# A change to a kernel

A Trainium2 kernel in raw Bass. Each change is traced through the code before it is run; then its result is given, and at the end why.

## The inputs

From the reference program:

~~~python
D_MODEL = 1024
BATCH = 1
SEQ = 1024
DEPTH = 1
CHUNK = 64
N_META = 16
Q_BLOCK = 128
NEG_INF = -1e30
RMS_EPS = 1e-6
ROPE_BASE = 10000.0
MLA_HEADS = 8
MLA_Q_LORA = 256
MLA_KV_LORA = 128
MLA_NOPE = 64
MLA_ROPE = 32
MLA_V = 64
DSA_HEADS = 8
DSA_HEAD_DIM = 64
IDX_HEADS = 8
IDX_DIM = 64
K_SEL_MAX = 256
REL_BUCKETS = 32
REL_MAX_DIST = 128
N_GROUPS = 4
EXPERTS_PER_GROUP = 8
N_EXPERTS = N_GROUPS * EXPERTS_PER_GROUP
TOP_K_EXPERTS = 2
D_EXPERT = 256
MOE_BLOCK = 128
IN_SPLITS = (
    MLA_Q_LORA,
    MLA_KV_LORA,
    MLA_ROPE,
    DSA_HEADS * DSA_HEAD_DIM,
    DSA_HEADS * DSA_HEAD_DIM,
    DSA_HEADS * DSA_HEAD_DIM,
    IDX_HEADS * IDX_DIM,
    IDX_DIM,
    IDX_HEADS,
    D_MODEL,
    D_MODEL,
)
IN_COLS = (MLA_Q_LORA + MLA_KV_LORA + MLA_ROPE + 3 * DSA_HEADS * DSA_HEAD_DIM
           + IDX_HEADS * IDX_DIM + IDX_DIM + IDX_HEADS + 2 * D_MODEL)
kernel_name = "hybrid_mla_dsa_hmoe_chunk_causal"
_drawn_inputs = setup_inputs
def setup_inputs(seed: int = 0) -> dict:
    key = jax.random.key(seed)
    ks = jax.random.split(key, 24)
    f32 = jnp.float32
    nrm = lambda k, shape, fan: jax.random.normal(k, shape, f32) * (fan ** -0.5)
    gain = lambda k, shape: 1.0 + 0.05 * jax.random.normal(k, shape, f32)
    H_A_OUT = MLA_HEADS * MLA_V
    H_B_OUT = DSA_HEADS * DSA_HEAD_DIM
    return {
        "x": jax.random.normal(ks[0], (BATCH, SEQ, D_MODEL), f32),
        "meta_tokens": jax.random.normal(ks[1], (N_META, D_MODEL), f32),
        "norm_mix_g": gain(ks[2], (DEPTH, D_MODEL)),
        "w_in": nrm(ks[3], (DEPTH, D_MODEL, IN_COLS), D_MODEL),
        "mla_cq_norm_g": gain(ks[4], (DEPTH, MLA_Q_LORA)),
        "mla_ckv_norm_g": gain(ks[5], (DEPTH, MLA_KV_LORA)),
        "w_mla_uq": nrm(ks[6], (DEPTH, MLA_Q_LORA, MLA_HEADS * (MLA_NOPE + MLA_ROPE)), MLA_Q_LORA),
        "w_mla_ukv": nrm(ks[7], (DEPTH, MLA_KV_LORA, MLA_HEADS * (MLA_NOPE + MLA_V)), MLA_KV_LORA),
        "w_branch_a": nrm(ks[8], (DEPTH, H_A_OUT, D_MODEL), H_A_OUT),
        "w_branch_b": nrm(ks[9], (DEPTH, H_B_OUT, D_MODEL), H_B_OUT),
        "w_out": nrm(ks[10], (DEPTH, D_MODEL, D_MODEL), D_MODEL),
        "rel_bias": 0.5 * jax.random.normal(ks[11], (REL_BUCKETS, DSA_HEADS), f32),
        "norm_ffn_g": gain(ks[12], (DEPTH, D_MODEL)),
        "w_router_group": nrm(ks[13], (DEPTH, D_MODEL, N_GROUPS), D_MODEL),
        "b_router_group": 0.01 * jax.random.normal(ks[14], (DEPTH, N_GROUPS), f32),
        "w_router_expert": nrm(ks[15], (DEPTH, D_MODEL, N_EXPERTS), D_MODEL),
        "b_router_expert": 0.01 * jax.random.normal(ks[16], (DEPTH, N_EXPERTS), f32),
        "w_exp_gate": nrm(ks[17], (DEPTH, N_EXPERTS, D_MODEL, D_EXPERT), D_MODEL),
        "w_exp_up": nrm(ks[18], (DEPTH, N_EXPERTS, D_MODEL, D_EXPERT), D_MODEL),
        "w_exp_down": nrm(ks[19], (DEPTH, N_EXPERTS, D_EXPERT, D_MODEL), D_EXPERT),
        "norm_final_g": gain(ks[20], (D_MODEL,)),
    }
def setup_inputs(seed=0):
    import zlib
    import numpy as np
    out = dict(_drawn_inputs(seed))
    spreads = {}
    factors = {'mla_cq_norm_g': 3.721,
     'mla_ckv_norm_g': 3.914,
     'b_router_group': 13.826,
     'b_router_expert': 13.754,
     'rel_bias': 3.605}
    for name, (base, spread) in spreads.items():
        noise = np.random.default_rng([zlib.crc32(name.encode()), seed]).standard_normal(out[name].shape)
        drawn = base * np.exp(spread * noise) if base else spread * noise
        out[name] = __import__('jax').numpy.asarray(drawn.astype(out[name].dtype))
    for name, factor in factors.items():
        out[name] = (out[name] * factor).astype(out[name].dtype)
    return out
~~~

## The kernel

This version passes the check below. Parts that the changes do not touch are left out, as marked.

~~~python
from contextlib import ExitStack
import numpy as np
import concourse.bass as bass
from concourse import mybir
ALU = mybir.AluOpType
# ... lines 6 to 11 stand in the diff
D = 1024
T = 1024
META = 16
L = META + T
KT = D // P
NB = T // P
EPS = 1e-6
NEG = -1e30
QL, KVL, ROPE, NOPE, VD = 256, 128, 32, 64, 64
H = 8
HD = 64
QKD = NOPE + ROPE
KSEL = 256
NG, EPG, NE, FE = 4, 8, 32, 256
BUCKETS, MAXD = 32, 128
C_LR, C_QB, C_KB, C_VB, C_QI, C_KI, C_WI, C_GA, C_GB = 0, 416, 928, 1440, 1952, 2464, 2528, 2536, 3560
LR = QL + KVL + ROPE
WID = [META + P * (i + 1) for i in range(NB)]
OFF = [sum(WID[:i]) for i in range(NB + 1)]
THIRD = [(0, 347), (347, 694), (694, L)]
REL = L + P
OVF = 15
NBLK = NE + OVF + 1
# ... lines 35 to 49 left out
    for at, table in ((K_COS, np.cos(ang)), (K_SIN, np.sin(ang))):
# ... lines 51 to 63 left out
def hybrid_layer(nc, a, out):
    ctx = ExitStack()
    with ctx:
        base = (nc.sbuf_base if isinstance(nc.sbuf_base, int) else nc.sbuf_base()) + 31 & ~31
        def at(name, shape, dt, off):
            return nc.alloc_sbuf_tensor_at(name, shape, dt, offset=base + off)
        in_use = []
        def sem(name):
            in_use.append(nc.alloc_semaphore(name=name))
            return in_use[-1]
# ... lines 74 to 76 left out
                def _(pool):
                    numbers = sorted(s.num for s in in_use)
                    while numbers:
                        run = 1
                        while run < len(numbers) and numbers[run] == numbers[0] + run:
                            run += 1
                        pool.sem_clear(range(numbers[0], numbers[0] + run))
                        numbers = numbers[run:]
# ... lines 85 to 89 left out
        ps = ctx.enter_context(nc.psum_tensor("ps", [P, 8, 512], F32))
        flat = ps[:, :, :].rearrange("p b n -> p (b n)")
# ... lines 92 to 96 left out
        def keep(name, cols, dt=F32):
# ... lines 98 to 102 left out
        R_H, R_Q, R_K, R_V = 12288, 12288 + 33280, 12288 + 33280 + 32768, 12288 + 2 * 33280 + 32768
        R_M = R_V + 18432
        R_S = R_M + 9472
        R_W = R_S + 18944
        R_X = R_W + 33280
# ... lines 108 to 121 left out
        cnt = keep("cnt", NB)
        cand = keep("cand", NB, I32)
# ... lines 124 to 126 left out
        need = keep("need", NB)
# ... lines 128 to 134 left out
        ident = con[:, K_ID:K_ID + P]
        hT = at("hT", [P, KT, L], F32, R_H)
# ... lines 137 to 139 left out
        mask = at("mask", [P, OFF[NB]], BF16, R_M)
        score = at("score", [P, OFF[NB]], F32, R_S)
        wslot = [at(f"wslot{k}", [P, KT, 512], F32, R_W + 16384 * k) for k in range(2)]
# ... lines 143 to 148 left out
        relf = at("relf", [H, REL], F32, R_M)
        s_con, s_gain, s_x, s_sq, s_nh, s_var, s_rstd, s_xn, s_tr, s_hT, s_cb = map(
            sem, ["s_con", "s_gain", "s_x", "s_sq", "s_nh", "s_var", "s_rstd", "s_xn", "s_tr", "s_hT", "s_cb"])
        s_wqi, s_wki, s_rel, s_relp, s_relc, s_reld = map(
            sem, ["s_wqi", "s_wki", "s_rel", "s_relp", "s_relc", "s_reld"])
        s_xs = [s_x] + [sem(f"s_x{k}") for k in range(1, 4)]
        rows = [P] * NB + [META]
        cols = [META + P * b for b in range(NB)] + [0]
        w_in = a["w_in"][0].rearrange("(k p) c -> p k c", p=P)
        with block() as blk:
            @blk.sync
            def _(sp):
                for b in range(9):
                    if b >= 4:
                        sp.wait_ge(s_xn, b - 3)
                    src = a["x"][0, P * b:P * (b + 1), :] if b < NB else a["meta_tokens"]
                    sp.dma_start(xb[b % 4][0:rows[b], :], src).then_inc(s_xs[b % 4], 16)
# ... lines 166 to 168 left out
                                     allow_slow_non_contiguous=True).then_inc(s_gain, 16)
                        sp.dma_start(gcq[:, :], a["mla_cq_norm_g"][0].rearrange("(k p) -> p k", p=P),
                                     allow_slow_non_contiguous=True).then_inc(s_gain, 16)
                        sp.dma_start(gckv[:, :], a["mla_ckv_norm_g"][0].rearrange("(k p) -> p k", p=P),
                                     allow_slow_non_contiguous=True).then_inc(s_gain, 16)
                    if b == 4:
# ... lines 175 to 182 stand in the diff
            def _(act):
                for b in range(9):
                    act.wait_ge(s_xs[b % 4], 16 * (b // 4 + 1))
                    if b:
                        act.wait_ge(s_sq, b)
                    act.activation(sqj[0:rows[b], :], xb[b % 4][0:rows[b], :], ACT.Square,
                                   accum_out=ss[0:rows[b], b:b + 1]).then_inc(s_sq, 1)
            @blk.gpsimd
            def _(pool):
                pool.memset(nhalf[:, :], -0.5).then_inc(s_nh, 1)
                pool.wait_ge(s_nh, 1)
                for b in range(9):
                    r = rows[b]
                    pool.wait_ge(s_sq, b + 1)
                    pool.tensor_scalar(var[0:r, b:b + 1], ss[0:r, b:b + 1], 1.0 / D, EPS,
                                       ALU.mult, ALU.add).then_inc(s_var, 1)
                    pool.wait_ge(s_var, b + 1)
                    pool.tensor_tensor(rstd[0:r, b:b + 1], var[0:r, b:b + 1], nhalf[0:r, b:b + 1],
                                       ALU.pow).then_inc(s_rstd, 1)
            @blk.vector
            def _(dve):
                def evac(b):
                    r = rows[b]
                    for half in range(2):
                        dve.wait_ge(s_tr, 2 * b + half + 1)
                        src = ps[:, (2 * b + half) % 4, :].rearrange("p (k n) -> p k n", k=4)[:, :, 0:r]
# ... lines 209 to 213 left out
                dve.tensor_copy(identb[:, :], ident).then_inc(s_cb, 1)
# ... lines 215 to 228 left out
                dve.tensor_copy(relf[:, :], flat[0:H, 4 * 512:4 * 512 + REL]).then_inc(s_relc, 1)
            @blk.tensor
            def _(pe):
                pe.wait_ge(s_con, 16)
                for b in range(9):
                    r = rows[b]
                    pe.wait_ge(s_xn, b + 1)
                    for half in range(2):
# ... lines 237 to 239 left out
                        for k in range(4):
                            c = P * (4 * half + k)
                            mm = pe.transpose(ps[:, n % 4, P * k:P * k + r], xn[b % 2][0:r, c:c + P],
                                              ident[0:r, 0:r])
                        mm.then_inc(s_tr, 1)
                pe.wait_ge(s_rel, 32)
                for c in range(0, REL, 512):
# ... lines 247 to 266 stand in the diff
            def _(pe):
                pe.wait_ge(s_hT, 18)
# ... lines 269 to 310 stand in the diff
                        act.wait_ge(s_sc, n - 1)
                    o = 3 * (n % 2) * 512
# ... lines 313 to 319 stand in the diff
                for n, (i, h) in enumerate(steps):
                    dve.wait_ge(s_re, n + 1)
                    dst = score[:, OFF[i]:OFF[i + 1]]
                    w = wi[:, H * i + h:H * i + h + 1]
# ... lines 324 to 345 stand in the diff
            def _(sp):
                for n, (g, t, part) in enumerate(gate_jobs):
                    sp.wait_ge(s_ge, n + 1)
                    sp.dma_start(gates_d[4 * g + t, :, 512 * part:512 * (part + 1)],
                                 stage[n % 4][:, :]).then_inc(s_gds[n % 4], 16)
                    if n in (7, 15):
                        gg = 2 + (n - 7) // 8
                        sp.dma_start(wslot[gg % 2][:, :, :],
                                     w_in[:, :, gate_cols[gg]:gate_cols[gg] + 512]).then_inc(s_gws[gg - 2], 16)
                    if n == 23:
                        sp.dma_start(wslot[0][:, :, 0:LR], w_in[:, :, 0:LR]).then_inc(s_lrw, 16)
# ... lines 357 to 361 left out
            def _(pe):
                for n, (g, t, part) in enumerate(gate_jobs):
                    if n == 0 or n == 8:
                        pe.wait_ge(s_g01, 32)
# ... lines 366 to 369 left out
                    for k in range(KT):
                        mm = pe.matmul(ps[:, n % 8, :], wslot[g % 2][:, k, P * t:P * (t + 1)],
                                       hT[:, k, META + 512 * part:META + 512 * (part + 1)],
                                       start=(k == 0), stop=(k == KT - 1))
                    mm.then_inc(s_gj, 1)
            @blk.scalar
            def _(act):
                for n in range(len(gate_jobs)):
                    act.wait_ge(s_gj, n + 1)
                    if n >= 4:
                        act.wait_ge(s_gds[n % 4], 16 * (n // 4))
                    act.activation(stage[n % 4][:, :], ps[:, n % 8, :], ACT.Sigmoid).then_inc(s_ge, 1)
                for k in range(4):
# ... lines 383 to 400 stand in the diff
                dve.wait_ge(s_tk, k + 1)
                dve.tensor_scalar(cand[:, first:NB], rej[:, first:NB], 1 << 30, None,
                                  ALU.bitwise_xor).then_inc(s_tk, 1)
                k += 2
                per = nsel + 4
# ... lines 406 to 412 stand in the diff
                    dve.wait_ge(s_tk, it * per + (k + nsel + 1))
                    dve.tensor_scalar(bitf[:, :], bitf[:, :], 0.5, None, ALU.mult).then_inc(s_tk, 1)
                    dve.wait_ge(s_tk, it * per + (k + nsel + 2))
                    dve.tensor_copy(biti[:, :], bitf[:, :]).then_inc(s_tk, 1)
                    dve.wait_ge(s_tk, it * per + (k + nsel + 3))
                    dve.scalar_tensor_tensor(cand[:, first:NB], cand[:, first:NB], biti[:, 0:1],
                                             rej[:, first:NB], ALU.bitwise_xor,
# ... lines 420 to 461 stand in the diff
            sem, ["s_qp", "s_qn", "s_qt", "s_qea", "s_qed", "s_kv", "s_kva", "s_kvd", "s_c4"])
        kv_jobs = [("k", h, n) for h in range(H) for n in range(3)] + [("v", t, 0) for t in range(9)]
        cosv = con[:, K_COS:K_COS + 144].rearrange("p (b f) -> p b f", b=9)
        sinv = con[:, K_SIN:K_SIN + 144].rearrange("p (b f) -> p b f", b=9)
        scale_a = float((NOPE + ROPE) ** -0.5)
        with block() as blk:
            @blk.tensor
            def _(pe):
                def transposes(b):
# ... lines 471 to 475 left out
                    for k in range(0 if b < NB else 2, 3):
                        pe.transpose(ps[:, 2 + b % 2, P * k:P * k + r], lrn[b % 2][0:r, P * k:P * (k + 1)],
                                     ident[0:r, 0:r])
                    pe.transpose(ps[0:96, 2 + b % 2, 384:384 + r], krx[b % 2][0:r, :],
                                 ident[0:r, 0:r]).then_inc(s_lt, 1)
                pe.wait_ge(s_lrw, 16)
                for b in range(9):
# ... lines 483 to 485 left out
                    for k in range(KT):
                        mm = pe.matmul(ps[0:r, b % 2, 0:LR], hT[:, k, cols[b]:cols[b] + r],
# ... lines 488 to 518 left out
                for n, (kind, i, part) in enumerate(kv_jobs):
# ... lines 520 to 524 left out
                    bank = ps[:, 4 + n % 4, :]
                    if kind == "k":
                        lo, hi = THIRD[part]
# ... lines 528 to 534 left out
            def rope_rows(act, b):
# ... lines 536 to 538 left out
                src = ps[NOPE:QKD, 2 + b % 2, 384:384 + r].unsqueeze(1).to_broadcast([ROPE, H, r])
                act.copy(KTa[NOPE:QKD, :, cols[b]:cols[b] + r], src).then_inc(s_ka, 1)
            def q_out(dve, b):
                dve.wait_ge(s_qt, b + 1)
                src = ps[0:QKD, 2 * (b % 2) + 1, :].rearrange("p (h n) -> p h n", h=4)
                dve.tensor_scalar(QTa[0:QKD, 4:8, P * b:P * (b + 1)], src, scale_a, None,
                                  ALU.mult).then_inc(s_qed, 1)
            def kv_copy(eng, n, done):
                kind, i, part = kv_jobs[n]
                eng.wait_ge(s_kv, n + 1)
                bank = ps[:, 4 + n % 4, :]
                copy = eng.copy if n % 2 == 0 else eng.tensor_copy
                if kind == "k":
                    lo, hi = THIRD[part]
                    copy(KTa[0:NOPE, i, lo:hi], bank[0:NOPE, 0:hi - lo]).then_inc(done, 1)
                else:
                    r = min(P, L - P * i)
                    copy(Va[0:r, i, :], bank[0:r, :]).then_inc(done, 1)
            @blk.scalar
            def _(act):
                for b in range(9):
                    r = rows[b]
                    act.wait_ge(s_lr, b + 1)
                    bank = ps[0:r, b % 2, :]
                    if b:
                        act.wait_ge(s_lsq, 2 * b)
                    if b < NB:
                        act.activation(lrj[0:r, 0:QL], bank[:, 0:QL], ACT.Square,
                                       accum_out=ss[0:r, 2 * b:2 * b + 1]).then_inc(s_lsq, 1)
                    else:
                        act.copy(ss[0:r, 2 * b:2 * b + 1], con[0:r, 0:1]).then_inc(s_lsq, 1)
                    act.activation(lrj[0:r, QL:QL + KVL], bank[:, QL:QL + KVL], ACT.Square,
                                   accum_out=ss[0:r, 2 * b + 1:2 * b + 2]).then_inc(s_lsq, 1)
# ... lines 572 to 574 left out
                for b in range(NB):
                    act.wait_ge(s_qt, b + 1)
                    src = ps[0:QKD, 2 * (b % 2), :].rearrange("p (h n) -> p h n", h=4)
                    act.mul(QTa[0:QKD, 0:4, P * b:P * (b + 1)], src, scale_a).then_inc(s_qea, 1)
# ... lines 579 to 581 left out
            def _(pool):
                for b in range(9):
                    r = rows[b]
                    pool.wait_ge(s_lsq, 2 * (b + 1))
                    for k, n in enumerate((QL, KVL)):
                        pool.tensor_scalar(var[0:r, 2 * b + k:2 * b + k + 1], ss[0:r, 2 * b + k:2 * b + k + 1],
                                           1.0 / n, EPS, ALU.mult, ALU.add).then_inc(s_lv, 1)
                    pool.wait_ge(s_lv, 2 * (b + 1))
                    pool.tensor_tensor(rstd[0:r, 2 * b:2 * b + 2], var[0:r, 2 * b:2 * b + 2],
                                       nhalf[0:r, 2 * b:2 * b + 2], ALU.pow).then_inc(s_lrs, 1)
# ... lines 592 to 678 left out
        def attention(tag, q_of, k_of, v, o_out, sparse, tbias, loads):
            (s_qk, s_mx, s_ml, s_ex, s_t, s_ea, s_ed, s_pv, s_rc, s_on, s_z) = map(
                sem, [tag + x for x in ("qk", "mx", "ml", "ex", "t", "ea", "ed", "pv", "rc", "on", "z")])
            s_tb = [sem(f"{tag}tb{h}") for h in range(H)] if sparse else None
            def copied(eng, k):
                eng.wait_ge(s_ea, k // 2 + 1)
                if k:
                    eng.wait_ge(s_ed, (k + 1) // 2)
            with block() as blk:
                @blk.sync
                def _(sp):
                    if sparse:
                        for h in range(H):
                            src = bass.AP(tensor=rel_d.tensor, offset=h * P * REL + P - 1,
                                          ap=[[REL - 1, P], [1, L]])
                            sp.dma_start(tbias[:, h, :], src).then_inc(s_tb[h], 16)
                    for dst, src, done, pairs in loads:
                        if pairs:
                            sp.wait_ge(s_qk, 2 * NB * pairs)
                        sp.dma_start(dst, src).then_inc(done, 16)
                @blk.tensor
                def _(pe):
                    def qk(n):
# ... lines 702 to 705 left out
                        for c in range(0, w, 512):
# ... lines 707 to 712 left out
                            else:
                                lo = max(c, w - 64)
# ... lines 715 to 722 left out
                    def turn(k):
                        kind, n, g = turns[k]
# ... lines 725 to 730 left out
                        bank = ps[:, 5 + k % 2, :]
# ... lines 732 to 761 left out
                def copies(eng, n, parity, late=False):
                    mine = range(of_step[n], of_step[n + 1])
                    for k in mine[2:] if late else mine[:2]:
                        if k % 2 != parity:
                            continue
                        kind, m, g = turns[k]
                        eng.wait_ge(s_t, k + 1)
                        copy = eng.copy if parity == 0 else eng.tensor_copy
                        bank = ps[:, 5 + k % 2, :]
                        if kind == "p":
                            if m >= 2:
                                eng.wait_ge(s_pv, m - 1)
# ... lines 774 to 781 left out
                def _(act):
                    def exp(n):
# ... lines 784 to 790 left out
                        src = sbias[n % 2][:, 0:w] if sparse else flat[:, o:o + w]
                        act.activation(pexp[n % 2][:, 0:w], src, ACT.Exp, bias=negm[:, n % 4:n % 4 + 1],
                                       scale=1.0, accum_out=den[:, n % 4:n % 4 + 1]).then_inc(s_ex, 1)
# ... lines 794 to 801 left out
                def _(dve):
                    def row_max(n):
# ... lines 804 to 821 left out
                        else:
                            dve.tensor_reduce(negm[:, n % 4:n % 4 + 1], flat[:, o:o + w], AX.X, ALU.max,
# ... lines 824 to 839 left out
                        dve.memset(pexp[k][:, :], 0.0).then_inc(s_z, 1)
                    row_max(0)
                    for n in range(NST + 2):
                        if n + 1 < NST:
                            row_max(n + 1)
                        copies(dve, n, 1)
# ... lines 846 to 872 stand in the diff
                            r = min(P, L - P * t)
                            mm = pe.matmul(bank[0:r, :], hT[:, k, P * t:P * t + r], bslot[0][:, k, :],
                                           start=(k == 0), stop=(k == KT - 1))
                        else:
                            lo, hi = THIRD[part] if kind == "k" else (META + 512 * part, META + 512 * (part + 1))
# ... lines 878 to 908 stand in the diff
        tbias = at("tbias", [P, H, L], F32, R_H)
        wbr = [at(f"wbr{k}", [P, 4, D], F32, (R_Q + 16384, R_K + 16640)[k]) for k in range(2)]
        s_wb = sem("s_wb")
        attention("b_", lambda j, i, u: QbT[64 * u:64 * u + 64, j, P * i:P * (i + 1)],
                  lambda j, u, c, m: KbT[64 * u:64 * u + 64, j, c:c + m], Vb, ObT, True, tbias,
                  [(wbr[k][:, :, :], a[name][0].rearrange("(k p) c -> p k c", p=P), s_wb, 0)
                   for k, name in enumerate(("w_branch_a", "w_branch_b"))])
        with block() as blk:
            @blk.gpsimd
            def _(pool):
                pool.wait_ge(s_wb, 32)
        recycle()
        wo = [at(f"wo{k}", [P, KT, 512], F32, (R_V, R_W + 16384)[k]) for k in range(2)]
        yT = at("yT", [P, KT, T], F32, R_H)
        gt = [at(f"gt{k}", [P, 2, 512], F32, R_X + 4096 * k) for k in range(2)]
        ytmp = [at(f"ytmp{k}", [P, 2, 512], F32, R_X + 8192 + 4096 * k) for k in range(2)]
        s_wo, s_gt, s_bp, s_y1, s_y2, s_y3 = map(
            sem, ["s_wo", "s_gt", "s_bp", "s_y1", "s_y2", "s_y3"])
        s_gts = [s_gt, sem("s_gt1")]
        with block() as blk:
            @blk.sync
            def _(sp):
                for n in range(16):
                    m, part = n // 2, n % 2
                    if n >= 2:
                        sp.wait_ge(s_y2, n - 1)
                    for br in range(2):
                        sp.dma_start(gt[n % 2][:, br, :], gates_d[8 * br + m, :, 512 * part:512 * (part + 1)]
                                     ).then_inc(s_gts[n % 2], 16)
                    if n == 1:
                        for k in range(2):
                            sp.dma_start(wo[k][:, :, :], a["w_out"][0].rearrange("(k p) c -> p k c", p=P)
                                         [:, :, 512 * k:512 * (k + 1)]).then_inc(s_wo, 16)
            @blk.tensor
            def _(pe):
                for n in range(16):
                    m, part = n // 2, n % 2
                    if n >= 4:
                        pe.wait_ge(s_y2, n - 3)
                    for br, src in enumerate((OaT, ObT)):
                        for k in range(4):
                            mm = pe.matmul(ps[:, 2 * (n % 4) + br, :], wbr[br][:, k, P * m:P * (m + 1)],
                                           src[:, k, 512 * part:512 * (part + 1)],
                                           start=(k == 0), stop=(k == 3))
                    mm.then_inc(s_bp, 1)
            @blk.vector
            def _(dve):
                for n in range(16):
                    m, part = n // 2, n % 2
# ... lines 958 to 967 left out
            def _(pool):
                for n in range(16):
                    m, part = n // 2, n % 2
                    pool.wait_ge(s_y1, n + 1)
                    pool.wait_ge(s_y2, n + 1)
                    pool.tensor_tensor(yT[:, m, 512 * part:512 * (part + 1)], ytmp[n % 2][:, 0, :],
                                       ytmp[n % 2][:, 1, :], ALU.add).then_inc(s_y3, 1)
# ... lines 975 to 981 left out
        s_gf, s_wr, s_xr, s_op, s_h1, s_s2, s_v2, s_r2, s_x2, s_xo, s_t2, s_t2a, s_t2d, s_rp, s_rl, s_rb = map(
            sem, ["s_gf", "s_wr", "s_xr", "s_op", "s_h1", "s_s2", "s_v2", "s_r2", "s_x2", "s_xo", "s_t2",
                  "s_t2a", "s_t2d", "s_rp", "s_rl", "s_rb"])
        s_xrs, s_xos = [s_xr, sem("s_xr1")], [s_xo, sem("s_xo1")]
        with block() as blk:
# ... lines 987 to 1045 left out
            def _(act):
                def turn(b):
# ... lines 1048 to 1050 left out
                    act.copy(x2T[b % 2][:, 0:4, :], ps[:, 4, :].rearrange("p (k n) -> p k n", k=4)).then_inc(s_t2a, 1)
                for b in range(NB):
# ... lines 1053 to 1055 left out
                    act.activation(sq2[:, :], h1[:, b, :], ACT.Square, accum_out=ss[:, b:b + 1]).then_inc(s_s2, 1)
# ... lines 1057 to 1060 left out
            def _(pool):
                for b in range(NB):
                    pool.wait_ge(s_s2, b + 1)
                    pool.tensor_scalar(var[:, b:b + 1], ss[:, b:b + 1], 1.0 / D, EPS, ALU.mult,
                                       ALU.add).then_inc(s_v2, 1)
                    pool.wait_ge(s_v2, b + 1)
                    pool.tensor_tensor(rstd[:, b:b + 1], var[:, b:b + 1], nhalf[:, b:b + 1],
                                       ALU.pow).then_inc(s_r2, 1)
# ... lines 1069 to 1101 left out
        wts = expert_weights(a, at, sem, R_K)
        tabs = moe_tables(nc, at, sem, block, ps, con, rl, upperb, onesb, R_H, wts)
        experts(nc, a, at, sem, block, ps, flat, con, h1, nhalf, tabs, xn2_d, ys_d, out, R_H, R_K, ss, var, rstd,
# ... lines 1105 to 1150 left out
    both = t("r_both", NB, NE, dt=BF16)
# ... lines 1152 to 1158 left out
    thr = t("r_thr", 2, 7)
# ... lines 1160 to 1165 left out
    tokf, hi, emp, tok2 = (t(f"r_tok{k}", NBLK) for k in range(4))
# ... lines 1167 to 1180 left out
        def _(sp):
            for u in range(U):
                load_expert(sp, wts, u, u)
        @blk.scalar
        def _(act):
            act.wait_ge(s_rx, 1)
            act.activation(e4[:, :, :], e4[:, :, :], ACT.Exp).then_inc(s_rx, 1)
            act.wait_ge(s_rx, 3)
            act.activation(ev[:, :, :], ev[:, :, :], ACT.Exp).then_inc(s_rx, 1)
# ... lines 1190 to 1361 left out
    ident = con[:, K_ID:K_ID + P]
    names = ["m_tk", "m_tx", "m_xa", "m_xd", "m_gu", "m_sg", "m_h1", "m_h2", "m_th", "m_ht",
             "m_y", "m_ya", "m_yd", "m_st", "m_dk", "m_xz", "m_wk", "m_ask"]
    S = {n: sem(n) for n in names}
# ... lines 1366 to 1369 left out
        def _(sp):
            with sp.Fori(1, NE // U) as r:
                for u in range(U):
                    sp.wait_ge(S["m_y"], r * U + (u + 1 - U))
                    load_expert(sp, wts, r * U + u, u)
# ... lines 1375 to 1564 left out
    S = {n: sem(n) for n in names}
# ... lines 1566 to 1571 left out
        def _(sp):
            with any_used(sp), sp.Fori(0, OVF) as b:
                with used(sp, b):
                    e = sp.value_load(ov_e[0:1, bass.ds(b, 1)], min_val=0, max_val=NE - 1)
                    sp.wait_ge(S["o_done"], b + 1)
                    load_expert(sp, wts, e, 0)
# ... lines 1578 to 1625 left out
        def _(act):
            with any_used(act), act.Fori(0, OVF) as b:
                with used(act, b):
                    act.wait_ge(S["o_gu"], b + 1)
                    act.activation(sg[:, :], ps[:, 2, 0:FE], ACT.Sigmoid).then_inc(S["o_sg"], 1)
# ... lines 1631 to 1660 left out
        def _(sp):
            sp.dma_start(gf[:, :], a["norm_final_g"].unsqueeze(0).to_broadcast([P, D])).then_inc(s_g, 16)
            for b in range(NB):
                if b >= 2:
                    sp.wait_ge(s_a2, b - 1)
                for k, t in enumerate((ya, yb)):
                    sp.dma_start(t[b % 2][:, :], ys_d[T * k + P * b:T * k + P * (b + 1), :]).then_inc(s_ls[b % 2], 16)
            for k in range(2):
                sp.wait_ge(s_sts[k], 16 * NB // 2)
        @blk.scalar
        def _(act):
            for b in range(NB + 1):
                if b < NB:
                    act.wait_ge(s_a2, b + 1)
                    if b:
                        act.wait_ge(s_sq, b)
                    act.activation(sq[:, :], h1[:, b, :], ACT.Square, accum_out=ss[:, b:b + 1]).then_inc(s_sq, 1)
                if b:
                    act.wait_ge(s_o, b)
                    act.dma_start(out[0, P * (b - 1):P * b, :], fo[(b - 1) % 2][:, :]).then_inc(s_sts[(b - 1) % 2], 16)
        @blk.gpsimd
        def _(pool):
            for b in range(NB):
                pool.wait_ge(s_sq, b + 1)
                pool.tensor_scalar(var[:, b:b + 1], ss[:, b:b + 1], 1.0 / D, EPS, ALU.mult, ALU.add).then_inc(s_v, 1)
                pool.wait_ge(s_v, b + 1)
                pool.tensor_tensor(rstd[:, b:b + 1], var[:, b:b + 1], nhalf[:, b:b + 1], ALU.pow).then_inc(s_r, 1)
# ... lines 1688 to 1720 left out
~~~

## The check

Each version is built for the chip and then run in the instruction-level simulator with its race detector on. The run must end, and the outputs must be finite and agree with the reference within bounds. A version can fail by a data race, a semaphore race, a deadlock, NaN or inf, wrong values, a read of memory that it has not written, or a refusal by the build. The simulator fills memory that was never written with NaN and refuses most reads of bytes that still belong to an earlier tile. The race detector takes semaphore waits and drains, with what follows from them, as order. Queue order serves between TensorE's matmuls and transposes, except in the row-tile case below; on another engine it does not order a compute instruction's write after an earlier compute instruction's read, whatever the distance. It also counts as data races, when nothing orders them, two engines on one PSUM bank and 32-partition quadrant, reads included; two matmuls from different row tiles of one tiling mode into one bank and quadrant; and two Pool instructions in which different Q7 cores both read or both write the same 16 partitions, the cores being counted from each operand's start partition. A wait on an engine's compute instruction covers its earlier compute instructions. Most reads of SBUF or PSUM bytes last written under another tensor's name are refused, padding included.

## Change 1, to the kernel above

~~~diff
--- before.py
+++ after.py
@@ -6,6 +6,7 @@
 ACT = mybir.ActivationFunctionType
 AX = mybir.AxisListType
 F32 = mybir.dt.float32
+F32R = mybir.dt.float32r
 BF16 = mybir.dt.bfloat16
 I32 = mybir.dt.int32
 P = 128
@@ -175,8 +176,7 @@
                         sp.dma_start(rb32[:, :], a["rel_bias"]).then_inc(s_rel, 16)
                         sp.dma_start(hot[:, :], a["hot"]).then_inc(s_rel, 16)
                 sp.dma_start(wslot[0][:, :, :], w_in[:, :, C_QI:C_QI + 512]).then_inc(s_wqi, 16)
-                sp.dma_start(wslot[1][:, :, 0:64], w_in[:, :, C_KI:C_KI + 64]).then_inc(s_wki, 16)
-                sp.dma_start(wslot[1][:, :, 64:136], w_in[:, :, C_KI:C_KI + 72]).then_inc(s_wki, 16)
+                sp.dma_start(wslot[1][:, :, 0:72], w_in[:, :, C_KI:C_KI + 72]).then_inc(s_wki, 16)
                 sp.wait_ge(s_relc, 1)
                 sp.dma_start(rel_d, relf[:, :].unsqueeze(1).to_broadcast([H, P, REL])).then_inc(s_reld, 16)
             @blk.scalar
@@ -247,20 +247,22 @@
                     n = min(512, REL - c)
                     pe.matmul(flat[0:H, 4 * 512 + c:4 * 512 + c + n], rb32[:, :], hot[:, c:c + n],
                               start=True, stop=True).then_inc(s_relp, 1)
-        QiT = at("QiT", [P, 4, T], F32, R_Q)
-        KiT = at("KiT", [P, L], F32, R_K)
+        Qi2 = at("Qi2", [P, H, T], F32R, R_Q)
+        KiHi = at("KiHi", [P, L], F32R, R_K)
+        KiLo = at("KiLo", [P, L], F32R, R_K + 4160)
+        wiT = at("wiT", [P, L], F32, R_K + 8320)
         rt = [at(f"rt{k}", [P, L], F32, R_V + 4160 * k) for k in range(2)]
-        s_ij, s_ie, s_wi, s_lg, s_re, s_sc, s_g01 = map(
-            sem, ["s_ij", "s_ie", "s_wi", "s_lg", "s_re", "s_sc", "s_g01"])
+        s_ij, s_ie, s_il, s_wp, s_wi, s_lg, s_re, s_sc, s_g01 = map(
+            sem, ["s_ij", "s_ie", "s_il", "s_wp", "s_wi", "s_lg", "s_re", "s_sc", "s_g01"])
         idx_jobs = [("q", t, n) for t in range(4) for n in range(2)] + [("k", 0, n) for n in range(3)]
-        steps = [(i, h) for i in range(NB) for h in range(H)]
+        steps = [(i + u, h) for i in range(0, NB, 2) for h in range(H) for u in range(2)]
         gate_cols = [C_GA, C_GA + 512, C_GB, C_GB + 512]
         with block() as blk:
             @blk.sync
             def _(sp):
                 sp.wait_ge(s_ij, 8)
                 sp.dma_start(wslot[0][:, :, :], w_in[:, :, gate_cols[0]:gate_cols[0] + 512]).then_inc(s_g01, 16)
-                sp.wait_ge(s_ij, 12)
+                sp.wait_ge(s_ij, 11)
                 sp.dma_start(wslot[1][:, :, :], w_in[:, :, gate_cols[1]:gate_cols[1] + 512]).then_inc(s_g01, 16)
                 sp.wait_ge(s_reld, 16)
             @blk.tensor
@@ -269,42 +271,47 @@
                 pe.wait_ge(s_wqi, 16)
                 for n, (kind, t, part) in enumerate(idx_jobs):
                     if n >= 4:
-                        pe.wait_ge(s_ie, n - 3)
+                        pe.wait_ge(s_il, 2 * (n - 3))
                     if kind == "q":
-                        lo, hi = META + 512 * part, META + 512 * (part + 1)
+                        rows_out, lo, hi = P, META + 512 * part, META + 512 * (part + 1)
                     else:
-                        pe.wait_ge(s_wki, 32)
-                        lo, hi = THIRD[part]
+                        pe.wait_ge(s_wki, 16)
+                        rows_out, (lo, hi) = 72, THIRD[part]
                     w = wslot[0] if kind == "q" else wslot[1]
                     for k in range(KT):
-                        mm = pe.matmul(ps[:, 4 + n % 4, 0:hi - lo], w[:, k, P * t:P * (t + 1)],
+                        mm = pe.matmul(ps[0:rows_out, 4 + n % 4, 0:hi - lo], w[:, k, P * t:P * t + rows_out],
                                        hT[:, k, lo:hi], start=(k == 0), stop=(k == KT - 1))
                     mm.then_inc(s_ij, 1)
-                pe.wait_ge(s_ie, 8)
+                pe.wait_ge(s_wp, 3)
                 for b in range(NB):
-                    for k in range(KT):
-                        mm = pe.matmul(ps[:, 7, H * b:H * (b + 1)], hT[:, k, cols[b]:cols[b] + P],
-                                       wslot[1][:, k, 128:136], start=(k == 0), stop=(k == KT - 1))
-                mm.then_inc(s_ij, 1)
-                pe.wait_ge(s_ie, 11)
+                    mm = pe.transpose(ps[:, 7, H * b:H * (b + 1)], wiT[64:72, cols[b]:cols[b] + P],
+                                      ident[64:72, 64:72])
+                mm.then_inc(s_wp, 1)
+                pe.wait_ge(s_il, 22)
                 for n, (i, h) in enumerate(steps):
                     if n >= 2:
                         pe.wait_ge(s_re, n - 1)
-                    o, j, p0 = 3 * (n % 2) * 512, h // 2, 64 * (h % 2)
+                    o = 3 * (n % 2) * 512
                     for c in range(0, WID[i], 512):
                         m = min(512, WID[i] - c)
-                        mm = pe.matmul(flat[:, o + c:o + c + m], QiT[p0:p0 + 64, j, P * i:P * (i + 1)],
-                                       KiT[p0:p0 + 64, c:c + m], start=True, stop=True)
+                        for part, keys in enumerate((KiHi, KiLo)):
+                            mm = pe.matmul(flat[:, o + c:o + c + m], Qi2[:, h, P * i:P * (i + 1)],
+                                           keys[:, c:c + m], start=(part == 0), stop=(part == 1))
                     mm.then_inc(s_lg, 1)
             @blk.scalar
             def _(act):
                 for n, (kind, t, part) in enumerate(idx_jobs):
                     act.wait_ge(s_ij, n + 1)
+                    bank = ps[:, 4 + n % 4, :]
                     if kind == "q":
-                        act.copy(QiT[:, t, 512 * part:512 * (part + 1)], ps[:, 4 + n % 4, :]).then_inc(s_ie, 1)
+                        for u in range(2):
+                            act.copy(Qi2[64 * u:64 * (u + 1), 2 * t + u, 512 * part:512 * (part + 1)],
+                                     bank[64 * u:64 * (u + 1), :]).then_inc(s_ie, 1)
                     else:
                         lo, hi = THIRD[part]
-                        act.copy(KiT[:, lo:hi], ps[:, 4 + n % 4, 0:hi - lo]).then_inc(s_ie, 1)
+                        act.copy(wiT[64:72, lo:hi], bank[64:72, 0:hi - lo]).then_inc(s_wp, 1)
+                        for u in range(2):
+                            act.copy(KiHi[64 * u:64 * (u + 1), lo:hi], bank[0:64, 0:hi - lo]).then_inc(s_ie, 1)
                 for n, (i, h) in enumerate(steps):
                     act.wait_ge(s_lg, n + 1)
                     if n >= 2:
@@ -313,7 +320,21 @@
                     act.activation(rt[n % 2][:, 0:WID[i]], flat[:, o:o + WID[i]], ACT.Relu).then_inc(s_re, 1)
             @blk.vector
             def _(dve):
-                dve.wait_ge(s_ij, 12)
+                for n, (kind, t, part) in enumerate(idx_jobs):
+                    bank = ps[:, 4 + n % 4, :]
+                    dve.wait_ge(s_ie, 2 * (n + 1))
+                    if kind == "q":
+                        for u in range(2):
+                            c = slice(512 * part, 512 * (part + 1))
+                            lead = Qi2[64 * u:64 * (u + 1), 2 * t + u, c].bitcast(F32)
+                            dve.tensor_tensor(Qi2[64 * (1 - u):64 * (2 - u), 2 * t + u, c],
+                                              bank[64 * u:64 * (u + 1), :], lead, ALU.subtract).then_inc(s_il, 1)
+                    else:
+                        lo, hi = THIRD[part]
+                        for u in range(2):
+                            dve.tensor_tensor(KiLo[64 * u:64 * (u + 1), lo:hi], bank[0:64, 0:hi - lo],
+                                              KiHi[0:64, lo:hi].bitcast(F32), ALU.subtract).then_inc(s_il, 1)
+                dve.wait_ge(s_wp, 4)
                 dve.tensor_scalar(wi[:, :], ps[:, 7, 0:H * NB], float(H ** -0.5 * HD ** -0.5), None,
                                   ALU.mult).then_inc(s_wi, 1)
                 dve.wait_ge(s_wi, 1)
@@ -324,22 +345,28 @@
                     if h == 0:
                         dve.tensor_scalar(dst, rt[n % 2][:, 0:WID[i]], w, None, ALU.mult).then_inc(s_sc, 1)
                     else:
-                        dve.wait_ge(s_sc, n)
+                        dve.wait_ge(s_sc, n - 1)
                         dve.scalar_tensor_tensor(dst, rt[n % 2][:, 0:WID[i]], w, dst, ALU.mult,
                                                  ALU.add).then_inc(s_sc, 1)
                 dve.wait_ge(s_sc, len(steps))
                 for i in range(NB):
                     dve.memset(score[0:64, OFF[i + 1] - 64:OFF[i + 1]], NEG).then_inc(s_sc, 1)
         stage = [at(f"stage{k}", [P, 512], F32, R_Q + 2048 * k) for k in range(4)]
-        eqm = at("eqm", [P, L], F32, R_K + 2304)
-        cum = at("cum", [P, L], F32, R_K + 2304 + 4160)
-        one = at("one", [P, L], F32, R_K + 2304 + 8320)
+        eqm = at("eqm", [P, L], F32, R_X + 0)
+        cum = at("cum", [P, L], F32, R_X + 4160)
+        one = at("one", [P, L], F32, R_X + 8320)
         s_gj, s_ge, s_gd, s_gw, s_lrw, s_tk, s_uw = map(
             sem, ["s_gj", "s_ge", "s_gd", "s_gw", "s_lrw", "s_tk", "s_uw"])
         s_gds = [s_gd] + [sem(f"s_gd{k}") for k in range(1, 4)]
         s_gws = [s_gw, sem("s_gw1")]
         wuq = at("wuq", [P, 2, H * QKD], F32, R_W + 16384)
         wukv = at("wukv", [P, H * 128], F32, R_W + 16384 + 6144)
+        candf = cand[:, :].bitcast(F32)
+        first = 1
+        nsel = NB - first
+        def count(dve, i, thr, op):
+            return dve.tensor_scalar(mask[:, OFF[i]:OFF[i + 1]], score[:, OFF[i]:OFF[i + 1]], thr, 0.0,
+                                     op, ALU.add, accum_out=cnt[:, i:i + 1])
         gate_jobs = [(g, t, n) for g in range(4) for t in range(4) for n in range(2)]
         with block() as blk:
             @blk.sync
@@ -383,18 +410,11 @@
                     act.wait_ge(s_gds[k], 16 * len(gate_jobs) // 4)
             @blk.vector
             def _(dve):
-                candf = cand[:, :].bitcast(F32)
-                first = 1
-                nsel = NB - first
-                def count(i, thr, op):
-                    return dve.tensor_scalar(mask[:, OFF[i]:OFF[i + 1]], score[:, OFF[i]:OFF[i + 1]], thr, 0.0,
-                                             op, ALU.add, accum_out=cnt[:, i:i + 1])
                 dve.memset(bitf[:, :], float(1 << 30)).then_inc(s_tk, 1)
                 dve.memset(biti[:, :], 1 << 30).then_inc(s_tk, 1)
-                dve.memset(one[:, :], 1.0).then_inc(s_tk, 1)
                 for i in range(first, NB):
-                    count(i, 0.0, ALU.is_ge).then_inc(s_tk, 1)
-                k = 3 + nsel
+                    count(dve, i, 0.0, ALU.is_ge).then_inc(s_tk, 1)
+                k = 2 + nsel
                 dve.wait_ge(s_tk, k)
                 dve.tensor_scalar(rej[:, first:NB], cnt[:, first:NB], KSEL - 0.5, -1.0, ALU.is_lt,
                                   ALU.mult).then_inc(s_tk, 1)
@@ -406,7 +426,7 @@
                 with dve.Fori(0, 31) as it:
                     dve.wait_ge(s_tk, it * per + k)
                     for i in range(first, NB):
-                        count(i, candf[:, i:i + 1], ALU.is_ge).then_inc(s_tk, 1)
+                        count(dve, i, candf[:, i:i + 1], ALU.is_ge).then_inc(s_tk, 1)
                     dve.wait_ge(s_tk, it * per + (k + nsel))
                     dve.tensor_scalar(rej[:, first:NB], cnt[:, first:NB], KSEL - 0.5, bitf[:, 0:1],
                                       ALU.is_lt, ALU.mult).then_inc(s_tk, 1)
@@ -420,42 +440,13 @@
                                              ALU.bitwise_xor).then_inc(s_tk, 1)
                 k += 31 * per
                 dve.wait_ge(s_tk, k)
-                for i in range(first, NB):
-                    count(i, candf[:, i:i + 1], ALU.is_gt).then_inc(s_tk, 1)
-                k += nsel
-                dve.wait_ge(s_tk, k)
-                dve.tensor_scalar(need[:, first:NB], cnt[:, first:NB], -1.0, float(KSEL), ALU.mult,
-                                  ALU.add).then_inc(s_tk, 1)
-                k += 1
-                dve.wait_ge(s_tk, k)
-                dve.memset(mask[:, 0:OFF[first]], 0.0).then_inc(s_tk, 1)
-                k += 1
-                for i in range(first, NB):
-                    s, w, thr = score[:, OFF[i]:OFF[i + 1]], WID[i], candf[:, i:i + 1]
-                    dve.tensor_scalar(eqm[:, 0:w], s, thr, None, ALU.is_equal).then_inc(s_tk, 1)
-                    dve.wait_ge(s_tk, k + 1)
-                    dve.tensor_tensor_scan(cum[:, 0:w], one[:, 0:w], eqm[:, 0:w], 0.0, ALU.mult,
-                                           ALU.add).then_inc(s_tk, 1)
-                    dve.wait_ge(s_tk, k + 2)
-                    dve.scalar_tensor_tensor(eqm[:, 0:w], cum[:, 0:w], need[:, i:i + 1], eqm[:, 0:w],
-                                             ALU.is_le, ALU.mult).then_inc(s_tk, 1)
-                    dve.wait_ge(s_tk, k + 3)
-                    dve.scalar_tensor_tensor(cum[:, 0:w], s, thr, eqm[:, 0:w], ALU.is_gt,
-                                             ALU.add).then_inc(s_tk, 1)
-                    dve.wait_ge(s_tk, k + 4)
-                    dve.tensor_scalar(mask[:, OFF[i]:OFF[i + 1]], cum[:, 0:w], -1.0, -NEG, ALU.add,
-                                      ALU.mult).then_inc(s_tk, 1)
-                    k += 5
-                dve.wait_ge(s_tk, k)
-                for i in range(NB):
-                    dve.memset(mask[0:64, OFF[i + 1] - 64:OFF[i + 1]], NEG).then_inc(s_tk, 1)
         cqT = at("cqT", [P, 2, T], F32, R_X)
         ckvT = at("ckvT", [P, L], F32, R_X + 8192)
-        lrn = [at(f"lrn{k}", [P, 384], F32, R_S + 1536 * k) for k in range(2)]
-        krx = [at(f"krx{k}", [P, 96], F32, R_S + 3072 + 384 * k) for k in range(2)]
-        lrj = at("lrj", [P, 384], F32, R_S + 3840)
-        rtmp = at("rtmp", [P, 4, H, 16], F32, R_S + 5376)
-        qtok = [at(f"qtok{k}", [P, H, QKD], F32, R_S + 7424 + 3072 * k) for k in range(2)]
+        lrn = [at(f"lrn{k}", [P, 384], F32, R_W + 28672 + 1536 * k) for k in range(2)]
+        krx = [at(f"krx{k}", [P, 96], F32, R_W + 31744 + 384 * k) for k in range(2)]
+        lrj = at("lrj", [P, 384], F32, R_X + 18496)
+        rtmp = at("rtmp", [P, 4, H, 16], F32, R_W + 26624)
+        qtok = [at(f"qtok{k}", [P, H, QKD], F32, R_X + 12352 + 3072 * k) for k in range(2)]
         s_lr, s_lsq, s_lv, s_lrs, s_ln, s_lc, s_lt, s_le, s_ka = map(
             sem, ["s_lr", "s_lsq", "s_lv", "s_lrs", "s_ln", "s_lc", "s_lt", "s_le", "s_ka"])
         s_qp, s_qn, s_qt, s_qea, s_qed, s_kv, s_kva, s_kvd, s_c4 = map(
@@ -846,27 +837,31 @@
                         copies(dve, n, 1, late=True)
                         if 1 <= n <= NST:
                             norm(n - 1)
-        OaT = at("OaT", [P, 4, T], F32, R_S)
-        ObT = at("ObT", [P, 4, T], F32, R_W)
-        bslot = [at("bslot", [P, KT, 512], F32, R_Q), wslot[0], wslot[1]]
+        OaT = at("OaT", [P, 4, T], F32, R_W)
+        ObT = at("ObT", [P, 4, T], F32, R_S)
+        bslot = [at("bslot0", [P, KT, 512], F32, R_Q), wslot[1], at("bslot2", [P, KT, 512], F32, R_Q + 16384)]
         s_bw = [sem(f"s_bw{k}") for k in range(3)]
         attention("a_", lambda j, i, u: QTa[0:QKD, 2 * j + u, P * i:P * (i + 1)],
                   lambda j, u, c, m: KTa[0:QKD, 2 * j + u, c:c + m], Va, OaT, False, None,
                   [(bslot[k][:, :, :], w_in[:, :, c:c + 512], s_bw[k], pairs)
-                   for k, c, pairs in ((1, C_QB, 0), (2, C_KB, 0), (0, C_VB, 2))])
+                   for k, c, pairs in ((1, C_QB, 0), (0, C_VB, 2))])
         QbT = at("QbT", [P, 4, T], F32, R_Q)
         KbT = at("KbT", [P, 4, L], F32, R_K)
         Vb = at("Vb", [P, 9, H * HD], F32, R_V)
-        s_bj, s_ba, s_bd = map(sem, ["s_bj", "s_ba", "s_bd"])
+        s_bj, s_ba = map(sem, ["s_bj", "s_ba"])
         b_jobs = ([("v", t, 0) for t in range(9)] + [("q", t, n) for t in range(4) for n in range(2)]
                   + [("k", t, n) for t in range(4) for n in range(3)])
+        s_fl = sem("s_fl")
         with block() as blk:
+            @blk.sync
+            def _(sp):
+                sp.dma_start(bslot[2][:, :, :], w_in[:, :, C_KB:C_KB + 512]).then_inc(s_bw[2], 16)
             @blk.tensor
             def _(pe):
                 for n, (kind, t, part) in enumerate(b_jobs):
                     pe.wait_ge(s_bw["vqk".index(kind)], 16)
                     if n >= 8:
-                        pe.wait_ge(s_ba if n % 2 == 0 else s_bd, n // 2 - 3)
+                        pe.wait_ge(s_ba, n - 7)
                     bank = ps[:, n % 8, :]
                     for k in range(KT):
                         if kind == "v":
@@ -878,31 +873,50 @@
                             mm = pe.matmul(bank[:, 0:hi - lo], bslot[1 if kind == "q" else 2][:, k, P * t:P * (t + 1)],
                                            hT[:, k, lo:hi], start=(k == 0), stop=(k == KT - 1))
                     mm.then_inc(s_bj, 1)
-            def b_copy(eng, n):
-                kind, t, part = b_jobs[n]
-                eng.wait_ge(s_bj, n + 1)
-                bank = ps[:, n % 8, :]
-                done = s_ba if n % 2 == 0 else s_bd
-                if kind == "q":
-                    dst, src, f = QbT[:, t, 512 * part:512 * (part + 1)], bank, float(HD ** -0.5)
-                elif kind == "k":
-                    lo, hi = THIRD[part]
-                    dst, src, f = KbT[:, t, lo:hi], bank[:, 0:hi - lo], 1.0
-                else:
-                    r = min(P, L - P * t)
-                    dst, src, f = Vb[0:r, t, :], bank[0:r, :], 1.0
-                if n % 2 == 0:
-                    eng.mul(dst, src, f).then_inc(done, 1)
-                else:
-                    eng.tensor_scalar(dst, src, f, None, ALU.mult).then_inc(done, 1)
             @blk.scalar
             def _(act):
-                for n in range(0, len(b_jobs), 2):
-                    b_copy(act, n)
+                for n, (kind, t, part) in enumerate(b_jobs):
+                    act.wait_ge(s_bj, n + 1)
+                    bank = ps[:, n % 8, :]
+                    if kind == "q":
+                        act.mul(QbT[:, t, 512 * part:512 * (part + 1)], bank, float(HD ** -0.5)).then_inc(s_ba, 1)
+                    elif kind == "k":
+                        lo, hi = THIRD[part]
+                        act.copy(KbT[:, t, lo:hi], bank[:, 0:hi - lo]).then_inc(s_ba, 1)
+                    else:
+                        r = min(P, L - P * t)
+                        act.copy(Vb[0:r, t, :], bank[0:r, :]).then_inc(s_ba, 1)
             @blk.vector
             def _(dve):
-                for n in range(1, len(b_jobs), 2):
-                    b_copy(dve, n)
+                dve.memset(one[:, :], 1.0).then_inc(s_fl, 1)
+                dve.memset(mask[:, 0:OFF[first]], 0.0).then_inc(s_fl, 1)
+                for i in range(first, NB):
+                    count(dve, i, candf[:, i:i + 1], ALU.is_gt).then_inc(s_fl, 1)
+                k = 2 + nsel
+                dve.wait_ge(s_fl, k)
+                dve.tensor_scalar(need[:, first:NB], cnt[:, first:NB], -1.0, float(KSEL), ALU.mult,
+                                  ALU.add).then_inc(s_fl, 1)
+                k += 1
+                dve.wait_ge(s_fl, k)
+                for i in range(first, NB):
+                    s, w, thr = score[:, OFF[i]:OFF[i + 1]], WID[i], candf[:, i:i + 1]
+                    dve.tensor_scalar(eqm[:, 0:w], s, thr, None, ALU.is_equal).then_inc(s_fl, 1)
+                    dve.wait_ge(s_fl, k + 1)
+                    dve.tensor_tensor_scan(cum[:, 0:w], one[:, 0:w], eqm[:, 0:w], 0.0, ALU.mult,
+                                           ALU.add).then_inc(s_fl, 1)
+                    dve.wait_ge(s_fl, k + 2)
+                    dve.scalar_tensor_tensor(eqm[:, 0:w], cum[:, 0:w], need[:, i:i + 1], eqm[:, 0:w],
+                                             ALU.is_le, ALU.mult).then_inc(s_fl, 1)
+                    dve.wait_ge(s_fl, k + 3)
+                    dve.scalar_tensor_tensor(cum[:, 0:w], s, thr, eqm[:, 0:w], ALU.is_gt,
+                                             ALU.add).then_inc(s_fl, 1)
+                    dve.wait_ge(s_fl, k + 4)
+                    dve.tensor_scalar(mask[:, OFF[i]:OFF[i + 1]], cum[:, 0:w], -1.0, -NEG, ALU.add,
+                                      ALU.mult).then_inc(s_fl, 1)
+                    k += 5
+                dve.wait_ge(s_fl, k)
+                for i in range(NB):
+                    dve.memset(mask[0:64, OFF[i + 1] - 64:OFF[i + 1]], NEG).then_inc(s_fl, 1)
             @blk.gpsimd
             def _(pool):
                 pool.wait_ge(s_reld, 16)
~~~

### Trace

1. Hunks, in order.
- `F32R` is added.
- The `w_in` key load becomes one DMA of 72 columns into `wslot[1]`; `s_wki` now ends at 16.
- `QiT`, `KiT` become `Qi2` (R_Q), `KiHi`, `KiLo`, `wiT` (R_K), with new `s_il`, `s_wp`; `steps` interleaves two blocks; the sync wait becomes `s_ij` 11.
- TensorE index jobs wait on `s_il`; key jobs write 72 rows; wi is obtained by transposes into bank 7; logits become two accumulating matmuls.
- ScalarE writes leading parts and `wiT`; VectorE writes remainders; the `s_sc` wait becomes n-1.
- `eqm`, `cum`, `one` move to R_X; `count` and `candf` are lifted; the final selection leaves the gate block (`s_tk`).
- `lrn`, `krx`, `lrj`, `rtmp`, `qtok` leave R_S.
- `OaT` and `ObT` swap regions; `bslot` changes; the K weights load inside the DSA projection block.
- That block's copies become ScalarE only (`s_ba`), and VectorE runs the selection there on `s_fl`.

2. The key load. `s_wki` receives one +16, and TensorE waits `s_wki, 16`. Columns 0:72 hold 64 keys and 8 wi columns (C_WI = C_KI + 64). The stationary slice is `w[:, k, 0:72]`, all written. It closes on those bounds.

3. Space in the index block. `Qi2` takes 8·1024·4 = 32768 bytes, and R_K − R_Q = 32768. The three R_K tensors take 12480 of 33280 bytes. They fit.

4. Arithmetic of the split. For head h = 2t+u, the leading part is in rows 64u..64u+63 and the remainder in the other half. `KiHi` and `KiLo` each fill both halves. `start=(part == 0)` with K = 128 gives (qhi+qlo)·khi + (qhi+qlo)·klo. All four products are present. Each VectorE subtract has one PSUM input and one SBUF input, both starting at row 64u (row 0 for keys). That respects the Trainium skill's PSUM page, which allows a VectorE instruction at most one PSUM tensor input.

5. Bank reuse among the index jobs. Job n uses bank 4 + n%4: jobs 0 to 3 take banks 4 to 7, jobs 4 to 7 take them again, and jobs 8, 9, 10 take banks 4, 5, 6. Before job n, TensorE runs `pe.wait_ge(s_il, 2 * (n - 3))`. Job 4 waits for 2, so job 0's two subtracts are done. Job 8 waits for 10 (job 4) and job 10 for 14 (job 6). Each subtract waits `s_ie, 2 * (n + 1)`, so ScalarE's copies of that bank are complete too. For jobs 0 to 10 the reuse is covered.

6. Bank 7 after the jobs. The transposes write `ps[:, 7, H * b:H * (b + 1)]`, and the last tenant is job 7 (7 % 4 = 3, bank 7). Its readers are two ScalarE copies and two VectorE subtracts, the latter raising `s_il` from 14 to 16. Do the transposes wait for 16?
- The wait directly before them is `pe.wait_ge(s_wp, 3)`.
- TensorE's largest earlier `s_il` wait is 14, before job 10.
- `pe.wait_ge(s_il, 22)` comes only after the transposes.

7. Could `s_wp` carry the order indirectly? `s_wp` reaches 3 through ScalarE's `wiT` copies for jobs 8, 9 and 10. ScalarE waits only `s_ij, n + 1` in this loop and never `s_il`. Those `s_ij` increments come from TensorE, whose knowledge stops at `s_il` 14. A wait on ScalarE's copy covers ScalarE's own reads of bank 7, but no VectorE instruction from job 7. VectorE's `s_wp, 4` wait orders its later wi read after the transposes, which is the opposite direction. So nothing orders job 7's subtracts, reading `bank[64 * u:64 * (u + 1), :]`, before the transposes that write columns 0:64 of the same bank on all 128 partitions. It is a write after read between two engines, and also two engines on one bank and quadrant. The old code had `pe.wait_ge(s_ie, 8)` there, when ScalarE was the only reader; the second reader arrived without a matching wait.

8. The transposes themselves. They read `wiT[64:72, ...]`, written under that name by ScalarE in three thirds covering 0:L, with `s_wp` 3 waited. The identity slice starts at row 64 as well. All eight share one row tile. Their inputs close here.

9. Logits and scores. Step n−2 belongs to the same i, so step n needs `s_sc` ≥ n−1, which is the new wait. At n = 2 (i=0, h=1) it waits for 1, the step-0 write. The last step, n = 63, waits for 62, covering step 61. Banks 0 to 2 and 3 to 5 alternate under `s_re, n - 1`, and `s_il, 22` frees banks 4 and 5 first.

10. The gate block loses one memset, and k goes from 3+nsel to 2+nsel. That agrees with two memsets and seven counts.

11. Lifetimes. `score` must survive from the index block to the selection. The printed R_S users, `lrn` and its companions and `OaT`, have moved, and `ObT` is written only in the later attention. The moved buffers run rtmp 26624..28672, lrn ..31744, krx ..32512 in R_W, behind `wukv`, which ends at 26624. `lrj` ends at R_X + 20032, which is 211776 plus `base`, or 1216 bytes under 212992 before `base`. Other R_X tenants stand in omitted lines.

12. The projection block. TensorE's `s_ba, n - 7` covers job n−8's copy. `bslot[2]` lands in R_Q+16384, past `QbT`, after attention a. `QbT` overwrites `bslot0` only from job 9, after all nine v jobs. `s_fl` counts 9, then 10, then 5 per block, matching k.

13. Weighing. The only open fault is the order on PSUM bank 7. Long key matmuls probably put the subtracts first in time, so values would survive, but the detector goes by waits, and none exists on any schedule. A builder refusal over float32r operands is a lesser possibility. The forecast is a data race between VectorE's job-7 subtracts and TensorE's wi transposes.

Verdict before the run: it fails with a data race (chance of passing: 6 in 100).

### Result

The version failed with a data race.

~~~text
PsumBankConflict: PSUM bank conflict (core 0): PE WRITE(ps) and the earlier DVE READ(ps) both use PSUM bank 7, partitions 0-31, and nothing orders them: the earlier instruction is DVE instruction #47 and engine PE is only synchronized with DVE instructions through #46.
Prior Instruction I-1039 : DVE TensorTensor wait:S[s_ie]>=16 out=[dt.float32r@Qi2_375_set+530944:[[8192, 64], [1, 512]]] in=[dt.float32@ps_set+3584:[[4096, 64], [1, 512]], dt.float32@Qi2_375_set+6656:[[8192, 64], [1, 512]]] op=AluOpType.subtract  update:S[s_il]++1
Current Instruction I-492 :  PE Matmult wait:S[s_wp]>=3 out=[dt.float32@ps_set+3584:[[4096, 128], [1, 8]]] in=[dt.float32@con_49_set+48448:[[756, 8], [1, 8]], dt.float32@wiT_378_set+66576:[[1040, 8], [1, 128]]] start_tensor_calc=True stop_tensor_calc=True is_transpose=True tile_size=(32, 128) tile_position=(64, 0) 
~~~

## Trying a fix

Steps 6 and 7 found it: I-1039, VectorE #47, is job 7's last subtract on bank 7, waiting `s_ie` 16; I-492 is the first transpose, waiting `s_wp` 3. TensorE knows VectorE through #46 only. A wait for `s_il` 16 must precede the transposes.

~~~diff
--- before.py
+++ after.py
@@ -283,4 +283,5 @@
                                        hT[:, k, lo:hi], start=(k == 0), stop=(k == KT - 1))
                     mm.then_inc(s_ij, 1)
+                pe.wait_ge(s_il, 16)
                 pe.wait_ge(s_wp, 3)
                 for b in range(NB):
~~~

Jobs 0 to 7 raise `s_il` twice each, so 16 covers both subtracts on bank 7, and through their `s_ie` waits the ScalarE copies too. Those subtracts need nothing from the transposes, so no cycle arises, and later `s_il` increments follow the counted ones on VectorE. The space in R_X and R_W, partly in left-out lines, and float32r accuracy near the selection threshold were hidden behind this stop. They remain the risks, but the printed counts and lifetimes agree. Chance of passing: 80 in 100.

The patched version passed the check.

The run confirms that one wait closes the reported conflict, and space and float32r raised no refusal in the simulator; the patched version was not run on a chip. It cures the fault and gives up only the forbidden overlap of the transposes with job 7's subtracts. The try's "job 7's last subtract" is false: offset 6656 = 6·1024 + 512 is head 6, u = 0, the first; the second also needed covering.

## Why change 1 failed

The deciding rule, stated in the check and in the Trainium skill's PSUM page, is that two engines on one bank and quadrant need an order, reads included. Before the change `pe.wait_ge(s_ie, 8)` gave it, while ScalarE alone read the bank.

On a chip the PSUM page says an overlap raises `PSUM_COLLISION` and mostly returns wrong read data. Job 10's matmuls and a ScalarE copy probably outlast the subtracts, but nothing enforces it; not run on a chip.

The trace in hindsight. Steps 6 and 7 decided it, and they hold. The sums recount: 12480 bytes for the three R_K tensors, R_X at 191744, `lrj` ending at 211776 with 1216 bytes spare before `base`, and `s_fl` counts 9 then 10. Step 11 rested partly on left-out lines (other R_X tenants). Step 13's doubt over float32r operands is settled for the build and the simulator by the patched version, which passed; so is the space. Its remark that the subtracts probably come first in time is a guess that no run on a chip tested.

To carry over. When a change adds a second engine reading a PSUM bank, check that every later access by another engine to the same bank and quadrant is ordered after that engine's last read, by a wait on its count or a drain, or by what follows from them. That includes accesses outside the loop whose reuse wait was updated.
